# A change to a kernel

A Trainium2 kernel in Tile. Each change is traced through the code before it is run; then its result is given, and at the end why.

## The inputs

From the reference program:

~~~python
D_MODEL = 1024
BATCH = 1
SEQ = 1024
DEPTH = 2
GRID_W = 64
CTX_LEN = 256
N_EVEN = (DEPTH + 1) // 2
N_ODD = DEPTH // 2
LRU_W = D_MODEL // 2
LRU_HEADS = 8
LRU_HD = LRU_W // LRU_HEADS
LRU_C = 8.0
CONV_W = 4
CONV_LEFT = 2
FFT_W = D_MODEL - LRU_W
FFT_GROUPS = 8
FFT_GD = FFT_W // FFT_GROUPS
AB_IN = 2 * LRU_W + FFT_W
NA_HEADS = 16
NA_HD = D_MODEL // NA_HEADS
NA_KH = 8
NA_KW = 16
FFN_HIDDEN = -(-8 * D_MODEL // (3 * 256)) * 256
EPS = 1e-6
kernel_name = 'hybrid_rglru_fnet_natten_dit_block'
_drawn_inputs = setup_inputs
def setup_inputs(seed: int = 0) -> dict:
    key = jax.random.key(seed)
    ks = jax.random.split(key, 25)
    D, F = D_MODEL, FFN_HIDDEN
    u = jax.random.uniform(ks[20], (N_EVEN, 2, LRU_W), jnp.float32, minval=0.9, maxval=0.999)
    a0 = u ** (1.0 / LRU_C)
    return {
        'x': _normal(ks[0], (BATCH, SEQ, D), 1.0),
        'c': _normal(ks[1], (BATCH, D), 1.0),
        'ctx': _normal(ks[2], (BATCH, CTX_LEN, D), 1.0),
        'c_ctx': _normal(ks[3], (D,), 1.0),
        'w_mod': _normal(ks[4], (DEPTH, D, 6 * D), 0.5 * D ** -0.5),
        'b_mod': _normal(ks[5], (DEPTH, 6 * D), 0.02),
        'g_pre_mix': 1.0 + _normal(ks[6], (DEPTH, D), 0.02),
        'g_post_mix': 1.0 + _normal(ks[7], (DEPTH, D), 0.02),
        'g_pre_ffn': 1.0 + _normal(ks[8], (DEPTH, D), 0.02),
        'g_post_ffn': 1.0 + _normal(ks[9], (DEPTH, D), 0.02),
        'w_ffn_gate': _normal(ks[10], (DEPTH, D, F), D ** -0.5),
        'w_ffn_up': _normal(ks[11], (DEPTH, D, F), D ** -0.5),
        'w_ffn_down': _normal(ks[12], (DEPTH, F, D), F ** -0.5),
        'w_in_ab': _normal(ks[13], (N_EVEN, D, AB_IN), D ** -0.5),
        'conv_w': _normal(ks[14], (N_EVEN, CONV_W, LRU_W), CONV_W ** -0.5),
        'conv_b': _normal(ks[15], (N_EVEN, LRU_W), 0.02),
        'lru_w_a': _normal(ks[16], (N_EVEN, 2, LRU_HEADS, LRU_HD, LRU_HD), LRU_HD ** -0.5),
        'lru_b_a': _normal(ks[17], (N_EVEN, 2, LRU_W), 0.02),
        'lru_w_i': _normal(ks[18], (N_EVEN, 2, LRU_HEADS, LRU_HD, LRU_HD), LRU_HD ** -0.5),
        'lru_b_i': _normal(ks[19], (N_EVEN, 2, LRU_W), 0.02),
        'lru_lam': jnp.log(a0) - jnp.log1p(-a0),
        'w_out_ab': _normal(ks[21], (N_EVEN, LRU_W + FFT_W, D), (LRU_W + FFT_W) ** -0.5),
        'w_qkv_na': _normal(ks[22], (N_ODD, D, 3 * D), D ** -0.5),
        'rpb_na': _normal(ks[23], (N_ODD, NA_HEADS, 2 * NA_KH - 1, 2 * NA_KW - 1), 0.1),
        'w_out_na': _normal(ks[24], (N_ODD, D, D), D ** -0.5),
    }
def setup_inputs(seed=0):
    import zlib
    import numpy as np
    out = dict(_drawn_inputs(seed))
    spreads = {}
    factors = {'g_pre_mix': 6.827,
     'g_post_mix': 6.564,
     'g_pre_ffn': 5.192,
     'g_post_ffn': 7.08,
     'lru_b_a': 8.0,
     'lru_b_i': 8.0,
     'rpb_na': 8.0}
    for name, (base, spread) in spreads.items():
        noise = np.random.default_rng([zlib.crc32(name.encode()), seed]).standard_normal(out[name].shape)
        drawn = base * np.exp(spread * noise) if base else spread * noise
        out[name] = __import__('jax').numpy.asarray(drawn.astype(out[name].dtype))
    for name, factor in factors.items():
        out[name] = (out[name] * factor).astype(out[name].dtype)
    return out
~~~

## The kernel

This version passes the check below. Parts that the changes do not touch are left out, as marked.

~~~python
from contextlib import ExitStack
import numpy as np
import concourse.bass as bass
import concourse.tile as tile
from concourse import mybir
F32 = mybir.dt.float32
F32R = mybir.dt.float32r
BF16 = mybir.dt.bfloat16
AF = mybir.ActivationFunctionType
ALU = mybir.AluOpType
PSUM = bass.MemoryType.PSUM
DRAM = bass.MemoryType.DRAM
P = 128
D = 1024
T = 1024
L = 256
TT = T + L
KD = D // P
NF = 22
HEADS = 16
EPS = 1e-6
NEG = -1e30
SEQ = 'C1o N1o S0 D4 R0e R0o T2e H2e L2e T2o H2o L2o E0e E0o C0e N0e V3 A3'
PREP = 1
# ... lines 25 to 31 stand in the diff
DUS = (1, 2, 2, 1)
DU = 1
# ... lines 34 to 39 stand in the diff
MD = (2, 2)
NS = 10
NX = 4
DWD = 6
DX = (4, 1, 1)
KD1 = 2
KM = 0
DM = 0
PB = 1
# ... lines 49 to 51 left out
TS = 26
SBUF0, SBUF1 = 1, 2
BLOCKS = ((0, 1, 2, 3), (4, 5, 6, 7))
CTX = (-2, -1)
class Ahead:
    def __init__(self, loads, depth, ready=None):
        self.loads, self.depth, self.ready, self.got, self.at, self.done = list(loads), depth, ready, [], 0, 0
    def take(self):
        self.at += 1
        return self[self.at - 1]
    def __getitem__(self, i):
        if self.ready is None:
            self.load(i + self.depth + 1)
        else:
            self.load(i + 1)
            self.finish(i + self.ready + 1)
            self.load(i + self.depth + 1)
        return self.got[i]
    def load(self, n):
        while len(self.got) < min(n, len(self.loads)):
            self.got.append(self.loads[len(self.got)]())
    def run(self, n):
        for i in range(self.at, self.at + n):
            self[i]
        self.finish()
    def finish(self, n=None):
        n = len(self.got) if n is None else min(n, len(self.got))
        while self.done < n:
# ... lines 80 to 90 stand in the diff
        ps = kern.t(kern.pp, [P, 512], F32, "g")
        for q, x in enumerate(xs):
            kern.nc.tensor.transpose(ps[:, q * P:(q + 1) * P], x[:, k * P:(k + 1) * P], kern.ident)
        return ps
    def vectors(self, k):
        return self.kern.G[self.l][self.i][:, 0, k:k + 1], self.kern.mt[self.l][:, 3 * self.i, 0, k:k + 1]
    def modulated(self, ps, k, *dsts):
        scale, bias = self.vectors(k)
        for dst in dsts:
            self.kern.nc.scalar.activation(dst, ps, AF.Identity, bias=bias, scale=scale)
    def first(self, rows):
        for k in range(4):
            self.first_of(rows, k)
    def first_of(self, rows, k):
        kern = self.kern
        nc = kern.nc
        xs = [rows[m] for m in range(4)]
        r = kern.row()
# ... lines 109 to 111 left out
        scale, bias = self.vectors(k)
        u = self.unit("B11", k)
        nc.scalar.activation(c11, ps, AF.Copy, scale=scale)
        self.modulated(ps, k, u[:, 0])
        nc.vector.scalar_tensor_tensor(u[:, 1], c11, bias, u[:, 0].bitcast(F32), op0=ALU.add, op1=ALU.subtract)
        self.modulated(self.turned(xs, k + 4), k + 4, b21)
        u = self.unit("B21", k)
        kern.split(b21, u[:, 0], u[:, 1], "dve")
    def second(self, rows):
        kern = self.kern
        xs = [rows[m] for m in range(4, 8)]
        dve, pool = kern.nc.vector.tensor_tensor, kern.nc.gpsimd.tensor_tensor
        sub = ALU.subtract
        for k in range(4):
            r = self.row()
            b12, b22 = r[:, :512], r[:, 512:]
            u = self.unit("B22", k)
            self.modulated(self.turned(xs, k + 4), k + 4, b22, u[:, 0])
            dve(u[:, 1], b22, u[:, 0].bitcast(F32), op=sub)
            ps = self.turned(xs, k)
            self.modulated(ps, k, b12)
            c11, b21 = self.kept[k]
            r1, r2, r3, r4 = (kern.t(kern.yp, [P, 512], F32, "y", bufs=kern.ny) for _ in range(4))
            kern.nc.vector.scalar_tensor_tensor(r1, ps, self.vectors(k)[0], c11, op0=ALU.mult, op1=sub)
            pool(r3, b22, b12, op=sub)
            dve(r2, b22, r1, op=sub)
            pool(r4, b21, r2, op=sub)
            for n, r, e in (("T1", r1, dve), ("T2", r2, dve), ("T3", r3, pool), ("T4", r4, dve)):
                u = self.unit(n, k)
                kern.nc.scalar.activation(u[:, 0], r, AF.Copy)
                e(u[:, 1], r, u[:, 0].bitcast(F32), op=sub)
class Weights:
    def __init__(self, kern, l, cx):
        self.kern, self.l, self.at, self.extra = kern, l, 0 if cx else 512, None
    def tile(self, tag, n, dt=F32R):
        return self.kern.t(self.kern.uw, [P, 2, n], dt, tag)
    def load(self, f):
        kern = self.kern
        self.f = f
        pool = self.extra if f % 2 and self.extra else kern.uw
        self.raw = [kern.t(pool if n in EX else kern.uw, [P, 1024], F32, n) for n in ("rg", "ru")]
        for i in range(2):
            kern.nc.sync.dma_start(out=self.raw[i], in_=kern.a["w_gu"][self.l, f, i])
    def sums(self):
        rg, ru = self.raw
# ... lines 157 to 159 left out
        pool(rs[3], rg[:, h1], ru[:, h1], op=ALU.subtract)
        pool(rs[1], ru[:, h1], ru[:, h2], op=ALU.add)
        pool(rs[2], rs[1], rg[:, h1], op=ALU.subtract)
        pool(rs[4], rg[:, h2], rs[2], op=ALU.subtract)
    def gate(self):
        u = self.tile("ga", 1024)
        self.kern.split(self.raw[0], u[:, 0], u[:, 1])
        self.ga = u
# ... lines 168 to 172 left out
    def up(self):
        u, b = self.tile("up", 1024), self.at
# ... lines 175 to 177 left out
class Pairs(Weights):
    def load(self, j):
        kern = self.kern
        self.raw = [kern.t(kern.uw, [P, 1024], F32, n) for n in ("rg", "ru")]
        for i in range(2):
            kern.nc.sync.dma_start(out=self.raw[i], in_=kern.a["w_qk"][8 * i + j])
class PostNorm:
    def __init__(self, kern, ms, gains, src, store, fast=False):
        self.kern, self.ms, self.gains, self.src, self.put, self.fast = kern, ms, gains, src, store, fast
        self.ys, self.sss, self.xs = {}, {}, {}
    def load(self, tiles):
        for i in tiles:
            m = self.ms[i]
            x = self.xs[i] = self.kern.xrow(m)
            self.kern.nc.sync.dma_start(out=x, in_=self.src(m))
    def done(self, i, half, c, y=None):
        kern = self.kern
# ... lines 195 to 206 left out
        st = kern.t(kern.small, [P, 1], F32, "ss", bufs=8)
        nc.gpsimd.tensor_tensor(st, ss[:, 0:1], ss[:, 1:2], op=ALU.add)
        r = kern.rstd_of(st)
        x1, x2 = (x[:, 512 * h:512 * h + 512] for h in (1 - half, half))
# ... lines 211 to 213 left out
        add.tensor_tensor(x2, x2, y, op=ALU.add)
        self.put(m, x)
class Keep:
    def __init__(self, done):
        self.done = done
    def load(self, tiles):
        pass
class Kernel:
    def __init__(self, ctx, tc, a, out, dbg=None, stage=99):
        self.ctx, self.tc, self.nc, self.a, self.out = ctx, tc, tc.nc, a, out
        self.dbg = dbg or {}
        self.stage = stage
        self.uid = 0
        self.spl = []
    def pool(self, name, bufs=1, space=None, side=None, stack=None):
        kw = dict(name=name, bufs=bufs)
        if space is not None:
            kw["space"] = space
        if side is not None:
            kw["side"] = side
        if space is not DRAM:
            kw["reuse_waits"] = "tile"
        return (stack or self.ctx).enter_context(self.tc.tile_pool(**kw))
    def t(self, pool, shape, dt=F32, tag=None, bufs=None):
        self.uid += 1
        kw = {"name": f"{tag}_{self.uid}", "tag": tag}
        if bufs is not None:
            kw["bufs"] = bufs
        return pool.tile(list(shape), dt, **kw)
    def open_w(self):
        st = self.w_stack = ExitStack()
        self.wraw = self.pool("wraw", bufs=2, side="right", stack=st)
        self.wsp = self.pool("wsp", bufs=2, side="right", stack=st)
    def unit(self):
        return self.t(self.units, [P, 2, 512], F32R, "u")
    def raw(self):
        return self.t(self.raws, [P, 512], F32, "r")
    def row(self):
        return self.unit().bitcast(F32).rearrange("p q n -> p (q n)")
# ... lines 253 to 255 left out
    def split(self, src, hi, lo, eng="act"):
        nc = self.nc
        i = nc.scalar.activation(hi, src, AF.Copy) if eng == "act" else nc.vector.tensor_copy(hi, src)
        j = nc.vector.tensor_tensor(lo, src, hi.bitcast(F32), op=ALU.subtract)
        self.spl.append((i, j))
    def before(self, first, then):
        info = mybir.DependencyInfo(mybir.DependencyClass.NoSync, mybir.DependencyReason.DATA)
        self.tc.add_manual_dep(then.ins, first.ins.name, info, reason="issue order")
# ... lines 264 to 269 left out
    def wload(self, src, unit=None):
        raw = self.raw()
        self.nc.sync.dma_start(out=raw, in_=src)
        return lambda: self.halves(raw, unit)
    def halves(self, raw, unit=None):
# ... lines 275 to 292 left out
        self.mraw = self.pool("mraw", bufs=n, side="left", stack=self.mraw_stack)
    def setup(self):
        nc, a = self.nc, self.a
        self.t(self.pool("even", side="right"), [P, 8], F32, "even")
        cp = self.const = self.pool("const", side="left")
# ... lines 298 to 323 left out
        self.x2 = {m: self.t(self.dram, [P, D], F32, f"x2_{m}") for m in range(-2, 8)}
# ... lines 325 to 333 left out
        st = {}
# ... lines 335 to 347 left out
        st = {"acc": {}}
# ... lines 349 to 374 left out
    def mod_finish(self, l, g, ps, pp, tag):
        nc, a = self.nc, self.a
        bias = self.t(self.mraw, [P, 512], F32, "mraw")
        nc.sync.dma_start(out=bias, in_=a["bmod"][l, g])
        mr = self.t(self.modp, [P, 512], F32, f"mg{max(g, 1)}")
        nc.vector.tensor_tensor(mr, ps, bias, op=ALU.add)
# ... lines 381 to 383 left out
        src = tp.rearrange("p s (v kk r) -> p v kk s r", v=2, kk=2)
# ... lines 385 to 424 left out
    def mixer(self):
# ... lines 426 to 445 left out
        def unit(k, s):
            _, n, ms, w = segs[s]
            ps = self.t(tp, [P, 512], F32, "t")
            for i, m in enumerate(ms):
                nc.tensor.transpose(ps[:, i * P:(i + 1) * P], xt[m][:, k * P:(k + 1) * P], self.ident)
            u = hT[k, s]
            self.modulate_split(ps, 0, 0, k, ((0, n, w),), (hfp, "hf"), u[:, 0], u[:, 1])
        def quarter(q):
            st = {}
            def step(r):
# ... lines 456 to 459 left out
                for j in range(4):
                    k = 4 * r + j
                    raw = self.t(mrp, [P, 512], F32, "mraw")
                    src = a["w_mod"][0, k * P:(k + 1) * P, 0:2048].rearrange("p (v c) -> p v c", v=2)
# ... lines 464 to 466 left out
            def finish():
# ... lines 468 to 472 left out
                src = pt.rearrange("p (v i) (w r) -> p v i w r", v=2, w=2)
# ... lines 474 to 495 left out
        early = {i: [self.t(z0p, [P, 512], F32, "z", bufs=4) for _ in range(2)] for i in first}
# ... lines 497 to 623 left out
        def lru_unit(ct, d):
# ... lines 625 to 629 left out
            rg = self.t(lp, [P, TT], F32, "gt0")
# ... lines 631 to 680 left out
        mods = [f for g in (1, 2) for f in self.mod_steps(0, g, tp, "t")]
# ... lines 682 to 805 left out
    def tok_block(self, ntile, nk, act, post, mid=None, fillers=(), start=0, every=1, order=None, apart=0, then=None):
        us = Ahead([lambda k=k, half=half: act(k, half) for half in range(2) for k in range(nk)], self.du)
        def mm(ps, i, j, w):
            u = us[j][i // 4]
            c = slice(i % 4 * P, i % 4 * P + P)
            k = j % nk
            self.mm3(ps, (u[:, 0, c], u[:, 1, c]), (w[:, 0], w[:, 1]), k == 0, k == nk - 1)
        for half in range(2):
# ... lines 814 to 829 left out
            for n, i in enumerate(order or range(ntile)):
# ... lines 831 to 837 left out
                if then and half:
                    post.load(order[n + 2:n + 3])
                    if n in then:
                        then[n]()
    def out_proj0(self, store, mid_last, cxp, then):
# ... lines 843 to 845 left out
        def wload(bi, half, k):
            c = slice(512 * half, 512 * half + 512)
            if k < 4:
                return self.wload(a["w_out0"][k * P:(k + 1) * P, c])
            j = k - 4
            if bi and half:
                if j < 3:
                    last[j] = self.t(self.uw, [P, (1, 1, 2)[j], 2, 512], F32, ("rg", "ru", "ga")[j])
                r = last[min(j, 2)][:, j // 3]
            else:
                r = self.unit().bitcast(F32)
            ra, rb = r[:, 0], r[:, 1]
            nc.sync.dma_start(out=ra, in_=a["w_outf"][0, j * P:(j + 1) * P, c])
            nc.sync.dma_start(out=rb, in_=a["w_outf"][1, j * P:(j + 1) * P, c])
            nc.vector.scalar_tensor_tensor(ra, rb, self.fsgw[:, j:j + 1], ra, op0=ALU.mult, op1=ALU.add)
            return lambda: self.halves(ra, bi and half and (lambda: self.t(self.uw, [P, 2, 512], F32R, f"s{k - 3}")))
        self.ws = Ahead([lambda b=b, half=half, k=k: wload(b, half, k) for b in range(2) for half in range(2) for k in range(8)], DW, DS[0])
        for bi, ms in enumerate((BLOCKS[0], BLOCKS[1] + CTX)):
            units = {}
            def act(k, half):
                if k in units:
                    return units[k]
                y = self.y0[k]
                u = self.unit()
                src = y[:, L:TT].rearrange("p (r c) -> p c r", c=64)[:, 8 * ms[0]:8 * ms[0] + 32, :]
                dst = [u[:, q].rearrange("p (c r) -> p c r", r=16) for q in range(2)]
                self.split(src, dst[0], dst[1])
                units[k] = [u]
                if bi:
                    c = self.t(cxp, [P, 2, L], F32R, f"cx{k}")
                    self.split(y[:, :L], c[:, 0], c[:, 1])
                    units[k].append(c)
                return units[k]
            def src(m):
                return a["ctx"][(m + 2) * P:(m + 3) * P, :] if m < 0 else a["xcm"][m * P:(m + 1) * P, :]
            def mid():
                self.ws.finish()
                self.ystack.close()
                self.open_u()
                xc = self.t(self.uw, [P, 2, 1024], F32R, "up").bitcast(F32)
                self.xrow = lambda m: self.row() if m >= 0 else xc[:, m + 2]
                mid_last()
            post = PostNorm(self, ms, gg, src, store, FAST)
            self.tok_block(len(ms), 8, act, post, bi and mid or None, order=bi and (4, 5, 0, 1, 2, 3), apart=8, then=bi and then)
    def open_u(self):
        self.u_stack = ExitStack()
        self.uw = self.pool("uw", side="left", stack=self.u_stack)
        for n in "rg up s2 s3 s1 s4 ga ru".split():
            k = {"rg": 1024, "ru": 1024, "up": 2048, "ga": 2048}.get(n, 1024)
            self.t(self.uw, [P, k], F32, n)
    def open_main(self):
        st = self.main_stack = ExitStack()
        self.pp = self.pool("ps_main", bufs=4, space=PSUM, stack=st)
        self.u2 = ExitStack()
        self.units = self.pool("units", bufs=NU, side="right", stack=self.u2)
    def open_y(self, nx=0, side="left", ny=4):
        self.ny = ny
        st = self.y_stack = ExitStack()
        self.yp = self.pool("y", side=side, stack=st)
        if nx:
            xp = self.pool("x", bufs=nx, side=side, stack=st)
            self.xrow = lambda m: self.t(xp, [P, D], F32, "x")
        else:
            self.xrow = lambda m: self.row()
    def load_scale(self, ms, src):
        xs = {}
        for m in ms:
            x = xs[m] = self.row()
# ... lines 914 to 920 stand in the diff
        def turn(k):
# ... lines 922 to 928 stand in the diff
                + [lambda: load(CTX)] + [lambda k=k: turn(k) for k in range(KD)])
    def ffn_up(self, l, W, T, hd, cx=None, fillers=()):
        nc, pp = self.nc, self.pp
        st = ExitStack()
        tp = self.pool("ut", side="left", stack=st)
        if not cx:
            W.extra = self.pool("ux", side="left", stack=st)
        add, sub = ALU.add, ALU.subtract
        pool, dve = nc.gpsimd.tensor_tensor, nc.vector.tensor_tensor
# ... lines 938 to 945 left out
        def plain(w1, w2):
            ps = self.t(pp, [P, 512], F32, "d")
            for k in range(KD):
                u, at = W.u[w2 if k // 4 else w1]
                c = slice(at + k % 4 * P, at + k % 4 * P + P)
                self.mm3(ps[:, :L], (u[:, 0, c], u[:, 1, c]), (cx[k][:, 0], cx[k][:, 1]), k == 0, k == KD - 1)
            return ps[:, :L]
        late = lambda: None
        for f in range(NF):
            def keep(n, h, f=f):
                if cx:
# ... lines 957 to 960 left out
            more = f + 1 < NF
            if more:
                W.load(f + 1)
            p1 = self.t(tp, [P, 512], F32, "p1", bufs=PB if cx else 2)
            ha = self.t(tp, [P, 512], F32, "ha", bufs=PB if cx else 2)
            hb = self.t(tp, [P, 512], F32, "hb", bufs=1 if cx else 2)
            ua, ub = (self.t(tp, [P, 512], F32, n) for n in ("ua", "ub"))
            ps = prod("A11", "B11", "d")
            nc.scalar.activation(p1, ps, AF.Copy)
            ps = prod("A12", "B21", "d")
            dve(ha, ps, p1, op=add)
            late()
            nc.scalar.activation(ha, ha, AF.Silu)
            if cx:
                pg = plain("A11", "A12")
                hc = self.t(tp, [P, L], F32, "hc", bufs=2)
                nc.scalar.activation(hc, pg, AF.Silu)
# ... lines 978 to 982 left out
            p5 = prod("S1", "T1", "d")
            dve(ub, p5, ub, op=add)
# ... lines 985 to 988 left out
            dve(ua, ps, p1, op=add)
# ... lines 990 to 992 left out
            dve(hb, p5, ua, op=add)
            pool(hb, hb, ub, op=ALU.mult)
            if cx or f % 2:
# ... lines 996 to 1000 left out
            if not cx:
                if f % 2:
                    ha0, s3 = even
                    dve(s3, hb, s3, op=sub)
                    keep("S2", s3)
                    dve(ha0, s3, ha0, op=add)
# ... lines 1007 to 1009 left out
                def late(f=f, ha=ha, hb=hb, ub=ub, keep=keep):
                    if f % 2:
                        dve(ub, ha, s3, op=sub)
# ... lines 1013 to 1016 left out
            if cx:
                pu = plain("A21", "A22")
                dve(hc, pu, hc, op=ALU.mult)
                nc.sync.dma_start(out=hd[NF // 2 + f // 4][:, f % 4 * L:f % 4 * L + L], in_=hc)
            if more:
                W.up()
            if fillers:
                fillers.pop(0)()
        late()
# ... lines 1026 to 1054 stand in the diff
        wp = self.pool("wd", side="right", stack=st)
        up = self.pool("sp", bufs=NS, side="left", stack=st)
        cp = self.pool("c", side="left", stack=st)
        xp = self.pool("x", bufs=NX, side="left", stack=st)
        add, sub = ALU.add, ALU.subtract
        pool, dve = nc.gpsimd.tensor_tensor, nc.vector.tensor_tensor
        self.xrow = lambda m: self.t(xp, [P, D], F32, "x")
        unit, self.unit = self.unit, lambda: self.t(up, [P, 2, 512], F32R, "u")
        K = NF // 2
        w = {}
        def wload(r, c, k):
            u = w[r, c, k] = self.t(wp, [P, 512], F32, f"w{r}{c}{k}")
            o = (2 * k + r) * P
            nc.sync.dma_start(out=u, in_=self.a["w_down"][l, o:o + P, 512 * c:512 * c + 512])
# ... lines 1069 to 1072 left out
        def ahead(n):
            p, k = divmod(n, K)
            need = (n + 1, K + 2 * k + 2, 3 * K + k + 1)[p] if p < 3 else 4 * K
            while loads and 4 * K - len(loads) < need + DWD:
                wload(*loads.pop(0))
# ... lines 1078 to 1082 left out
        def wsplit(n):
            p, k = divmod(n, K)
            _, r, c = prods[p]
            return self.halves(w[r, c, k])
        xs = Ahead([lambda n=n: xload(n) for n in range(7 * K)], DX[0], DX[1])
        ws = Ahead([lambda n=n: wsplit(n) for n in range(7 * K)], DX[2])
        with self.tc.high_priority(HP):
            ahead(0)
            xs.load(DX[0])
            if HS:
                self.spl = []
                xs.finish(HS)
                ws.load(HS)
# ... lines 1096 to 1098 left out
        p1, c11, p5, u4 = ([self.t(cp, [P, 512], F32, f"{n}{i}") for i in range(4)] for n in ("p1", "c11", "p5", "u4"))
        gg = []
        posts = [PostNorm(self, ms, gg, src, store, True) for ms in BLOCKS]
        def combine(p, i, ps):
            if p == 0:
                nc.scalar.activation(p1[i], ps, AF.Copy)
            elif p == 1:
                dve(c11[i], ps, p1[i], op=add)
                posts[0].done(i, 0, c11[i], c11[i])
            elif p == 2:
                nc.scalar.activation(p5[i], ps, AF.Copy)
            elif p == 3:
                dve(p1[i], ps, p1[i], op=add)
                dve(u4[i], p1[i], p5[i], op=add)
# ... lines 1113 to 1115 left out
            elif p == 5:
                dve(p1[i], ps, p1[i], op=add)
                dve(p5[i], p1[i], p5[i], op=add)
                posts[1].done(i, 1, p5[i], p5[i])
            else:
                dve(p1[i], ps, p1[i], op=add)
                posts[1].done(i, 0, p1[i])
        def mm(ps, i, u, v, k):
            c = slice(i * P, i * P + P)
            self.mm3(ps, (u[:, 0, c], u[:, 1, c]), (v[:, 0], v[:, 1]), k == 0, k == K - 1)
        for p in range(7):
            ps = [self.t(pp, [P, 512], F32, "dg"[p % 2]) for _ in range(4)]
            n0 = p * K
            apart = KD1 if p == 6 else KM
            if p in (4, 6):
                posts[p // 6].load(range(4))
            kept = []
            for k in range(K):
                ahead(n0 + k)
                if n0 + k == 2:
                    gg.append(self.gain_rows(l, 2, 0, cp, pp, "g"))
                u, v = xs.take(), ws.take()
# ... lines 1138 to 1140 left out
                if k < K - apart:
                    for i in range(4):
                        mm(ps[i], i, u, v, k)
                else:
                    kept.append((u, v))
            for i in range(4):
                for z, (u, v) in enumerate(kept):
                    mm(ps[i], i, u, v, K - apart + z)
                combine(p, i, ps[i])
        st.close()
        self.unit = unit
    def value_loads(self, unit, s1):
# ... lines 1153 to 1155 left out
        def src(r, c, k):
            return w[(4 * r + k) * P:(4 * r + k + 1) * P, 2048 + 512 * c:2560 + 512 * c]
        def raw(r, c, k):
            u = self.raw()
            self.nc.sync.dma_start(out=u, in_=src(r, c, k))
            return u
        def later(u):
            return lambda: self.halves(u, unit)
        def sum1(k):
            a, b = raw(0, 1, k), raw(1, 1, k)
            pool(s1(k), a, b, op=add)
            return later(s1(k))
        def sum2(k):
            a = raw(0, 0, k)
            pool(s1(k), s1(k), a, op=sub)
            return later(s1(k))
        def sum4(k):
            a = raw(1, 0, k)
            pool(a, a, s1(k), op=sub)
            return later(a)
        def sum3(k):
# ... lines 1177 to 1190 stand in the diff
            v = c.rearrange("p (z c) -> p z c", c=64)
            nc.scalar.activation(hi, v, AF.Copy)
            nc.vector.tensor_tensor(lo, v, hi.bitcast(F32), op=ALU.subtract)
            nc.sync.dma_start(out=self.vd[:, m + 2, half].rearrange("p z c -> p (z c)"),
                              in_=u.bitcast(F32).rearrange("p z c -> p (z c)"))
        def mm(ps, u, w, start, stop):
            for i, p in enumerate(ps):
                c = slice(i * P, i * P + P)
                self.mm3(p, (u[:, 0, c], u[:, 1, c]), (w[:, 0], w[:, 1]), start, stop)
# ... lines 1200 to 1205 stand in the diff
                w = self.ws.take()
                mm(d, tb.u[("B11", "B21")[r], k], w, k == 0, k == 3)
                mm(g, cx[4 * r + k], w, r == 0 and k == 0, r == 1 and k == 3)
# ... lines 1209 to 1226 stand in the diff
                mm(ps, tb.u[name, k], self.ws.take(), k == 0, k == 3)
            return enumerate(ps)
        pool = nc.gpsimd.tensor_tensor
        for i, ps in product("g", "T1"):
            nc.scalar.activation(p5[i], ps, AF.Copy)
        u4 = [self.t(vp, [P, 512], F32, "y", bufs=self.ny) for _ in range(4)]
        for i, ps in product("d", "T2"):
            dve(p1[i], ps, p1[i], op=add)
            pool(u4[i], p1[i], p5[i], op=add)
        for i, ps in product("g", "B22"):
            dve(u4[i], ps, u4[i], op=add)
            put(4 + i, 0, u4[i])
        for i, ps in product("d", "T3"):
            dve(p1[i], ps, p1[i], op=add)
            pool(p5[i], p1[i], p5[i], op=add)
            put(4 + i, 1, p5[i])
        for i, ps in product("g", "T4"):
            dve(p1[i], ps, p1[i], op=add)
            put(i, 1, p1[i])
    def queries_and_keys(self, W, T, cx):
        nc, pp = self.nc, self.pp
        st = ExitStack()
        tp = self.pool("qt", side="left", stack=st)
        add = ALU.add
        pool, dve = nc.gpsimd.tensor_tensor, nc.vector.tensor_tensor
        def put(c, scale, dst):
            n = c.shape[-1]
            u = self.t(tp, [P, 2, 512], F32R, "qo", bufs=2)
            nc.scalar.activation(u[:, 0, :n], c, AF.Copy, scale=scale)
            nc.vector.scalar_tensor_tensor(u[:, 1, :n], c, scale, u[:, 0, :n].bitcast(F32), op0=ALU.mult, op1=ALU.subtract)
            nc.sync.dma_start(out=dst, in_=u[:, :, :n].bitcast(F32))
# ... lines 1258 to 1265 left out
        for j in range(8):
            q, kt = self.qd[j], self.kd[j]
            more = j < 7
            if more:
                W.load(j + 1)
            p1, ha, hb, ua, ub = (self.t(tp, [P, 512], F32, n) for n in ("p1", "ha", "hb", "ua", "ub"))
            ps = prod("A11", "B11", "d")
            nc.scalar.activation(p1, ps, AF.Copy)
            ps = prod("A12", "B21", "d")
            dve(ha, ps, p1, op=add)
            put(ha, 0.125, q[:, :, 0:512])
# ... lines 1277 to 1281 left out
            p5 = prod("S1", "T1", "d")
            dve(ub, p5, ub, op=add)
# ... lines 1284 to 1287 left out
            dve(ua, ps, p1, op=add)
            pool(ub, ub, ua, op=add)
            put(ub, 0.125, q[:, :, 512:])
            dve(ua, p7, ua, op=add)
            dve(hb, p5, ua, op=add)
            put(hb, 1.0, kt[:, :, L + 512:])
            ps = prod("A22", "T4", "g")
            dve(ua, ps, ua, op=add)
            put(ua, 1.0, kt[:, :, L:L + 512])
            ps = self.t(pp, [P, 512], F32, "d")
            for k in range(KD):
                u, at = W.u["A22" if k // 4 else "A21"]
                c = slice(at + k % 4 * P, at + k % 4 * P + P)
                self.mm3(ps[:, :L], (u[:, 0, c], u[:, 1, c]), (cx[k][:, 0], cx[k][:, 1]), k == 0, k == KD - 1)
            put(ps[:, :L], 1.0, kt[:, :, 0:L])
            if more:
                W.up()
        st.close()
    def attention(self):
        nc, a = self.nc, self.a
        st = ExitStack()
        def pin(i):
            self.tc.keep_in_program_order(i)
            return i
        self.kst = ExitStack()
        op_ = self.pool("oT", side="left", stack=self.kst)
        self.oT = [self.t(op_, [P, T], F32, f"oT{j}") for j in range(8)]
        sps = self.pool("ps_s", bufs=1, space=PSUM, stack=st)
# ... lines 1316 to 1322 stand in the diff
        for b in bint:
            nc.gpsimd.memset(b[:, 0:256], 0.0)
            nc.gpsimd.memset(b[:, 640:896], 0.0)
        nc.gpsimd.memset(bedge[0][:, 256:512], 0.0)
        nc.gpsimd.memset(bedge[1][:, 0:256], 0.0)
        sc = self.t(sps, [P, 1536], F32, "s")
        pts = []
        for i in range(2):
            pt = [self.t(ptp, [P, 6, 256], F32R, f"pt{i}{q}") for q in range(2)]
# ... lines 1332 to 1336 left out
        def prep(h):
# ... lines 1338 to 1340 left out
            kt = self.t(kd, [P, TT], F32, "kd")
            qt = self.t(qd, [P, 2, T], F32, "qd")
            for e in range(2):
                nc.sync.dma_start(out=kt[64 * e:64 * e + 64, :], in_=self.kd[j][own, e, :])
                nc.sync.dma_start(out=qt[64 * e:64 * e + 64, :, :], in_=self.qd[j][own, :, :])
# ... lines 1346 to 1355 left out
        def scores(n):
            h, i = divmod(n, 8)
            kt, qt, _ = heads[h]
            def local(i, at):
                ta, tb = max(i - 1, 0), min(i + 1, 7)
                nl = (tb - ta + 1) * P
                at = at - nl if at == 512 else at
                for q in range(2):
                    pin(nc.tensor.matmul(sc[:, at:at + nl], qt[:, q, i * P:(i + 1) * P], kt[:, L + ta * P:L + ta * P + nl],
                                     start=(q == 0), stop=(q == 1)))
            local(i, 512)
            for e in range(2):
                for q in range(2):
                    pin(nc.tensor.matmul(sc[:, 512 + L * e:512 + L * e + L], qt[:, q, (i + e) * P:(i + e + 1) * P], kt[:, 0:L],
                                     start=(q == 0), stop=(q == 1)))
            local(i + 1, 1024)
        live, pt_of, pos = {}, {}, {}
        def max_of(n):
# ... lines 1374 to 1378 left out
            w = nl + L
            ps = sc[:, 512 - nl:512 + L] if i % 2 == 0 else sc[:, 768:1024 + nl]
            bias = bedge[0] if i == 0 else bedge[1] if i == 7 else bi[:, 256:896] if i % 2 == 0 else bi[:, 0:640]
# ... lines 1382 to 1384 left out
            pin(nc.vector.tensor_tensor_reduce(out=s[:, :w], in0=ps, in1=bias[:, :w], op0=ALU.add, op1=ALU.min, scale=-1.0,
                                               scalar=3e38, accum_out=mx))
            live[n] = (s[:, :w], mx, sm, nl)
        def exp_of(n):
            s, mx, sm, _ = live[n]
            pin(nc.scalar.activation(s, s, AF.Exp, scale=-1.0, bias=mx, accum_out=sm))
# ... lines 1391 to 1393 left out
        def normal_of(n):
            s, _, sm, nl = live[n]
            pin(nc.gpsimd.tensor_tensor(s, s, sm.to_broadcast([P, nl + L]), op=ALU.mult))
        def turn(n):
            h, i = divmod(n, 8)
            pb, half = divmod(i, 2)
            pt = pt_of[n // 2] = pts[n // 2 % 2]
            s, _, _, nl = live.pop(n)
            tp = self.t(tps, [P, 5, P], F32, "pt")
            cx = [nl, nl + P] if half == 0 else [0, P]
            loc = [q * P + (L if half else 0) for q in range(nl // P)]
            if half == 0 and nl == 384:
                order, i0 = loc[0:1] + cx + loc[1:], 0
            else:
                order, i0 = cx + loc, 1
# ... lines 1409 to 1428 left out
        def rows(p):
# ... lines 1430 to 1441 left out
        def add(p):
            own, _ = rows(p)
# ... lines 1444 to 1462 left out
        st.close()
    def out_proj1(self, src, store, mid_last, then):
        gg = [self.gain_rows(1, 1, 0, self.yp, self.pp, "g")]
        self.ws = Ahead(self.wrows(self.a["w_out1"], 0, 8) * 2, DW, DS[2])
        for bi, ms in enumerate(BLOCKS):
            units = {}
            def act(k, half, ms=ms, units=units):
                if k not in units:
                    u = self.unit()
                    units[k] = [u]
                    self.split(self.oT[k][:, ms[0] * P:ms[0] * P + 512], u[:, 0], u[:, 1])
                return units[k]
            self.tok_block(len(ms), 8, act, PostNorm(self, ms, gg, src, store, FAST),
                           mid_last if bi else None, order=bi and range(4), apart=8, then=bi and then)
    def run(self):
# ... lines 1478 to 1480 left out
        self.raws = self.pool("raws", bufs=NR, side="right")
        self.open_main()
        cst = ExitStack()
        cp = self.pool("cx", side="right", stack=cst)
        self.open_y(side="right", ny=6)
        x1, x2, x3 = (lambda m: self.x1[m]), (lambda m: self.x2[m]), (lambda m: self.x3[m])
        cx, rows = [], {}
        def normed(m, apart=False):
            x = rows[m]
            if apart:
                rows[m] = self.row()
            self.norm_scale(x, rows[m])
        def first0():
            self.ws.run(8)
            for m in range(4):
                normed(m)
            tb.first(rows)
        def then0():
            W.load(0)
            W.sums()
            W.gate()
        def ctx0():
            for m in CTX:
                self.norm_scale(rows[m], rows[m])
            for k in range(KD):
                ps = self.t(self.pp, [P, 512], F32, "g")
                for z, m in enumerate(CTX):
                    nc.tensor.transpose(ps[:, z * P:(z + 1) * P], rows[m][:, k * P:(k + 1) * P], self.ident)
                u = self.t(cp, [P, 2, L], F32R, f"cx{k}")
                self.modulate_split(ps, 0, 1, k, ((0, L, 1),), (self.yp, "y"), u[:, 0], u[:, 1])
                cx.append(u)
        def store1(m, x):
            nc.sync.dma_start(out=self.x1[m], in_=x)
            rows[m] = x
        tb = Blocks(self, 0)
        W = Weights(self, 0, True)
        self.du = DUS[0]
        self.out_proj0(store1, first0, cp, {0: then0, 1: ctx0, 2: lambda: normed(4), 3: lambda: normed(5), 4: lambda: normed(6)})
        normed(7, True)
        W.splits()
        W.up()
        tb.second(rows)
        self.y_stack.close()
        hd = [self.t(self.dram, [P, 2, T], F32, f"hd{i}") for i in range(NF // 2)]
        hd += [self.t(self.dram, [P, 4 * L], F32, f"hc{i}") for i in range((NF + 3) // 4)]
        self.open_mraw(2)
        mods = [f for g in range(3) for f in self.mod_steps_dve(1, g, self.pp, "g", (0, 1) if g == 0 else (0,))]
        self.ffn_up(0, W, tb, hd, cx, mods[:9])
# ... lines 1529 to 1539 stand in the diff
        cx = []
        self.vd = self.t(self.dram, [P, 10, 2, 4, 256], F32, "vd")
        self.qd = [self.t(self.dram, [P, 2, T], F32, f"qd{j}") for j in range(8)]
        self.kd = [self.t(self.dram, [P, 2, TT], F32, f"kd{j}") for j in range(8)]
        def store2(m, x):
            nc.sync.dma_start(out=self.x2[m], in_=x)
# ... lines 1546 to 1553 stand in the diff
        s1 = {}
        def s1_of(k):
# ... lines 1556 to 1576 stand in the diff
        W.gate()
        W.splits()
        W.up()
        self.queries_and_keys(W, tb, cx)
# ... lines 1581 to 1586 stand in the diff
        self.open_y(6, side="right")
        tb = Blocks(self, 1)
        W = Weights(self, 1, False)
        rows.clear()
        def mid2():
            self.ws.run(8)
            for m in range(4):
                normed(m)
            tb.first(rows)
            self.kst.close()
            self.open_u()
        def then2():
            W.load(0)
            W.sums()
            W.gate()
        def store3(m, x):
            getattr(nc, STQ).dma_start(out=self.x3[m], in_=x)
            rows[m] = x
        self.du = DUS[2]
        self.out_proj1(x2, store3, mid2, {0: lambda: (then2(), normed(4)), 1: lambda: normed(5), 2: lambda: normed(6)})
        normed(7, True)
        W.splits()
        W.up()
        tb.second(rows)
        self.y_stack.close()
        hd = {(n, i): self.t(self.dram, [P, 2, 512], F32, f"h{n}{i}") for n in ("A11", "A12", "A22", "S1", "S2", "S3", "S4")
              for i in range((NF + 3) // 4)}
        self.ffn_up(1, W, tb, hd, None)
        self.u_stack.close()
        self.u2.close()
# ... lines 1617 to 1619 left out
        self.main_stack.close()
def dft_tables():
    def cs(n, rows, cols, scale):
        m = (np.arange(rows)[:, None] * np.arange(cols)[None, :]) % n
        ang = 2.0 * np.pi * m / n
        return (np.cos(ang) * scale).astype(np.float32), (np.sin(ang) * scale).astype(np.float32)
    cx, sx = cs(1024, 512, 512, 1.0 / 256.0)
# ... lines 1627 to 1632 left out
    return cx, sx, cc, sc, xd
def fourier_order():
    return [(g, j, True) for g in range(8) for j in range(33)] + [(g, j, False) for g in range(8) for j in range(1, 32)]
def prep(x, c, ctx, c_ctx, w_mod, b_mod, g_pre_mix, g_post_mix, g_pre_ffn, g_post_ffn, w_ffn_gate, w_ffn_up, w_ffn_down,
# ... lines 1637 to 1642 left out
    o["cc"] = np.stack([np.asarray(c)[0], np.asarray(c_ctx)]).reshape(2, KD, P).transpose(2, 1, 0)
# ... lines 1644 to 1655 left out
    o["gpre"] = np.stack([np.asarray(g_pre_mix), np.asarray(g_pre_ffn)], 1).reshape(2, 2, KD, P).transpose(3, 0, 1, 2)
# ... lines 1657 to 1667 left out
    cp = np.concatenate([np.asarray(conv_w)[0], np.asarray(conv_b)], 0)
# ... lines 1669 to 1682 left out
    order = fourier_order()
# ... lines 1684 to 1737 left out
~~~

## The check

Each version is built for the chip and then run in the instruction-level simulator with its race detector on. The run must end, and the outputs must be finite and agree with the reference within bounds. A version can fail by a data race, a semaphore race, a deadlock, NaN or inf, wrong values, a read of memory that it has not written, or a refusal by the build. The simulator fills memory that was never written with NaN and refuses most reads of bytes that still belong to an earlier tile. Tile gives a tile its slot at its first write; tiles of one tag take their slots in the order in which the code first writes them, while other ready work may be reordered; a deadlock over slots is found when the kernel is built.

## Change 1, to the kernel above

~~~diff
--- before.py
+++ after.py
@@ -25,7 +25,7 @@
 HIPRI = 600
 SBUFS = 6
 ORDER = 'qd kd bias s ot vd pt'
-ASIDE = 'left'
+ASIDE = ("qd", "kd", "bias")
 NU = 28
 DW = 4
 DS = (1, 2, 1, 1)
@@ -34,6 +34,7 @@
 DH = 2
 NR = 4
 KL = 8
+KL0 = 3
 EX = ("ru",)
 HP = 600
 HS = 1
@@ -80,11 +81,11 @@
             self.got[self.done] = self.got[self.done]()
             self.done += 1
 class Blocks:
-    def __init__(self, kern, l, i=1, row=None):
+    def __init__(self, kern, l, i=1, row=None, early=None):
         self.kern, self.l, self.i, self.u, self.kept = kern, l, i, {}, []
-        self.row = row or kern.row
+        self.row, self.early = row or kern.row, early or kern.unit
     def unit(self, name, k):
-        u = self.u[name, k] = self.kern.unit()
+        u = self.u[name, k] = self.early() if name in ("B11", "B21") else self.kern.unit()
         return u
     def turned(self, xs, k):
         kern = self.kern
@@ -914,7 +915,7 @@
             self.nc.sync.dma_start(out=x, in_=src(m))
             self.norm_scale(x, x)
         return xs
-    def turn_steps(self, tb, rows, src, cx, cp):
+    def turn_steps(self, tb, rows, src, cx, vp):
         nc = self.nc
         def load(ms):
             rows.update(self.load_scale(ms, src))
@@ -922,7 +923,7 @@
             ps = self.t(self.pp, [P, 512], F32, "g")
             for z, m in enumerate(CTX):
                 nc.tensor.transpose(ps[:, z * P:(z + 1) * P], rows[m][:, k * P:(k + 1) * P], self.ident)
-            u = self.t(cp, [P, 2, L], F32R, f"cx{k}")
+            u = self.t(vp["cx"], [P, 2, L], F32R, f"cx{k}")
             self.modulate_split(ps, 1, 0, k, ((0, L, 1),), None, u[:, 0], u[:, 1])
             cx.append(u)
         return ([lambda: load(BLOCKS[0])] + [lambda k=k: tb.first_of(rows, k) for k in range(4)]
@@ -1026,29 +1027,30 @@
         st.close()
     def ffn_down(self, l, blocks, hd, src, store, gg, fillers=((), ()), start=(0, 0), every=(1, 1), between=None):
         def load(b, i):
-            h = self.unit().bitcast(F32)
+            h = self.hunit().bitcast(F32) if b == 0 else self.unit().bitcast(F32)
             self.nc.sync.dma_start(out=h, in_=hd[i][:, :, 512 * b:512 * b + 512])
             return h
         def loadc(i):
-            h = self.row()
+            h = self.hunit("c", 2).bitcast(F32).rearrange("p q n -> p (q n)")
             n = min(4, NF - 4 * i) * L
             self.nc.sync.dma_start(out=h[:, :n], in_=hd[NF // 2 + i][:, :n])
             return h
-        h = Ahead([lambda b=b, i=i: load(b, i) for b in range(2) for i in range(NF // 2)], DH)
-        hc = Ahead([lambda i=i: loadc(i) for i in range((NF + 3) // 4)], 1)
+        nc4 = (NF + 3) // 4
+        h = Ahead([lambda b=b, i=i: load(b, i) for b in range(2) for _ in range(2) for i in range(NF // 2)], DH)
+        hc = Ahead([lambda i=i: loadc(i) for _ in range(2) for i in range(nc4)], 1)
         for b, ms in enumerate(blocks):
             if b and between:
                 between()
             def act(k, half, b=b, ms=ms):
                 u = [self.unit()]
                 with self.tc.issue_after(self.last[0].ins) if b + half + k == 0 else ExitStack():
-                    self.split(h[NF // 2 * b + k // 2][:, k % 2], u[0][:, 0], u[0][:, 1])
+                    self.split(h[NF // 2 * (2 * b + half) + k // 2][:, k % 2], u[0][:, 0], u[0][:, 1])
                 if len(ms) > 4:
                     u.append(self.unit())
-                    self.split(hc[k // 4][:, k % 4 * L:k % 4 * L + L], u[1][:, 0, :L], u[1][:, 1, :L])
+                    self.split(hc[nc4 * half + k // 4][:, k % 4 * L:k % 4 * L + L], u[1][:, 0, :L], u[1][:, 1, :L])
                 return u
             self.tok_block(len(ms), NF, act, PostNorm(self, ms, gg, src, store, b == 1 and l == 1), None, fillers[b], start[b], every[b],
-                           order=b and l and range(4), apart=KL)
+                           order=b and range(4), apart=KL if l else KL0)
     def ffn_down1(self, l, hd, src, store):
         nc, pp = self.nc, self.pp
         st = ExitStack()
@@ -1177,14 +1179,14 @@
             a, b = raw(0, 0, k), raw(0, 1, k)
             pool(a, a, b, op=sub)
             return later(a)
-        plain = [lambda r=r, c=c, k=k: self.wload(src(r, c, k), unit) for c in range(2) for r in range(2) for k in range(4)]
+        plain = [lambda r=r, c=c, k=k: self.wload(src(r, c, k), unit) for c in (1, 0) for r in range(2) for k in range(4)]
         sums = [lambda f=f, k=k: f(k) for f in (sum1, sum2, sum4, sum3) for k in range(4)]
         return plain + sums + [lambda k=k: self.wload(src(1, 1, k), unit) for k in range(4)]
     def values_of(self, vp, tb, rows, cx):
         nc, pp = self.nc, self.pp
         dve = nc.vector.tensor_tensor
         add = ALU.add
-        p1, p5 = ([self.t(vp, [P, 512], F32, f"{n}{i}") for i in range(4)] for n in ("p", "q"))
+        p5, p1 = ([self.t(vp, [P, 512], F32, f"{n}{i}") for i in range(4)] for n in ("q", "p"))
         def put(m, half, c):
             u = self.t(vp, [P, 2, 512], F32R, "vo", bufs=2).rearrange("p q (z c) -> p (q z) c", c=P)
             hi, lo = u[:, :, :64], u[:, :, 64:]
@@ -1200,6 +1202,12 @@
         def banks(tag, n=4):
             return [self.t(pp, [P, 512], F32, tag) for _ in range(n)]
         g = banks("g", 2)
+        for k in range(KD):
+            mm(g, cx[k], self.ws.take(), k == 0, k == KD - 1)
+        for i, m in enumerate(CTX):
+            put(m, 1, g[i])
+        tb.second(rows)
+        g = banks("g", 2)
         for r in range(2):
             d = banks("d")
             for k in range(4):
@@ -1209,18 +1217,12 @@
             if r == 0:
                 for i in range(4):
                     nc.scalar.activation(p1[i], d[i], AF.Copy)
-                tb.second(rows)
         for i in range(4):
             c = self.t(vp, [P, 512], F32, "y", bufs=self.ny)
             dve(c, d[i], p1[i], op=add)
             put(i, 0, c)
         for i, m in enumerate(CTX):
             put(m, 0, g[i])
-        g = banks("g", 2)
-        for k in range(KD):
-            mm(g, cx[k], self.ws.take(), k == 0, k == KD - 1)
-        for i, m in enumerate(CTX):
-            put(m, 1, g[i])
         def product(tag, name):
             ps = banks(tag)
             for k in range(4):
@@ -1316,7 +1318,7 @@
         tps = self.pool("ps_pt", bufs=2, space=PSUM, stack=st)
         ops = self.pool("ps_o", bufs=1, space=PSUM, stack=st)
         size = {"qd": 2, "kd": 2, "ot": 2, "vd": 2, "s": SBUFS}
-        pools = {n: self.pool(n, bufs=size.get(n, 1), side=ASIDE, stack=st) for n in ORDER.split()}
+        pools = {n: self.pool(n, bufs=size.get(n, 1), side="right" if n in ASIDE else "left", stack=st) for n in ORDER.split()}
         ptp, vd, bp, sp, ot, kd, qd = (pools[n] for n in ("pt", "vd", "bias", "s", "ot", "kd", "qd"))
         bint = [self.t(bp, [P, 896], F32, f"bi{i}") for i in range(2)]
         bedge = [self.t(bp, [P, 512], F32, f"be{e}") for e in range(2)]
@@ -1529,11 +1531,15 @@
         self.mraw_stack.close()
         self.u_stack.close()
         cst.close()
+        self.u2.close()
+        fst = ExitStack()
+        early = self.pool("early", bufs=8, side="right", stack=fst)
+        self.u2 = ExitStack()
+        self.units = self.pool("units", bufs=NU - 8, side="right", stack=self.u2)
         self.open_y(6, ny=6)
         self.open_mraw()
         gg = [self.gain_rows(0, 2, w, self.yp, self.pp, "g") for w in range(2)]
         cst = ExitStack()
-        cp = self.pool("cxq", side="right", stack=cst)
         vst = ExitStack()
         vp = {}
         rows.clear()
@@ -1546,8 +1552,13 @@
             if m >= 4:
                 rows[m] = self.row()
                 self.norm_scale(x, rows[m])
+        hst = ExitStack()
+        hp = self.pool("hrow", side="left", stack=hst)
+        self.hunit = lambda tag="h", n=3: self.t(hp, [P, 2, 512], F32R, tag, n)
         def between():
+            hst.close()
             self.mraw_stack.close()
+            vp["cx"] = self.pool("cxq", side="right", stack=cst)
             vp["u"] = self.pool("vu", bufs=4, side="right", stack=vst)
         def vrow():
             return self.t(vp["v"], [P, 1024], F32, "s1", bufs=2)
@@ -1556,21 +1567,24 @@
             if k // 2 not in s1:
                 s1[k // 2] = vrow()
             return s1[k // 2][:, 512 * (k % 2):512 * (k % 2) + 512]
-        tb = Blocks(self, 1, 0, vrow)
+        tb = Blocks(self, 1, 0, vrow, lambda: self.t(early, [P, 2, 512], F32R, "u"))
         down = self.wrows(self.a["w_down"][0], 0, NF)
         self.ws = Ahead(down * 2 + self.value_loads(lambda: self.t(vp["u"], [P, 2, 512], F32R, "u"), s1_of), DW, DS[1])
         self.du = DUS[1]
         self.ffn_down(0, (BLOCKS[0] + CTX, BLOCKS[1]), hd, x1, store2, gg,
-                      (mods[9:], self.turn_steps(tb, rows, x2, cx, cp)), (0, TS), (2, 1), between)
+                      (mods[9:], self.turn_steps(tb, rows, x2, cx, vp)), (0, TS), (2, 1), between)
         self.y_stack.close()
         self.u_stack = ExitStack()
         vp["v"] = self.yp = self.pool("v", side="left", stack=self.u_stack)
         vrow()
+        self.t(vp["v"], [P, 512], F32, "y", bufs=self.ny)
         self.values_of(vp["v"], tb, rows, cx)
         self.u_stack.close()
         vst.close()
         self.u_stack = ExitStack()
         self.uw = self.pool("uq", side="left", stack=self.u_stack)
+        for n in "rg ru ga s4 s1 s3 s2 up".split():
+            self.t(self.uw, [P, 2048 if n in ("ga", "up") else 1024], F32, n)
         W = Pairs(self, 1, True)
         W.load(0)
         W.sums()
@@ -1581,6 +1595,7 @@
         self.u_stack.close()
         cst.close()
         self.u2.close()
+        fst.close()
         self.main_stack.close()
         self.attention()
         self.open_main()
~~~

### Trace

1. The hunks, in order.
 - `ASIDE` becomes a tuple of pool names, and `KL0 = 3` is added.
 - `Blocks` takes `early`, which serves B11 and B21.
 - `turn_steps` takes the dict `vp` and uses `vp["cx"]`.
 - `ffn_down` loads `h` twice per block and `hc` twice in block 0. Block 0 loads come from `hunit` (tags "h" with 3 slots and "c" with 2). `order` and `apart` change for l = 0.
 - `value_loads` visits c as (1, 0), and the q/p tiles are named in the other order.
 - `values_of` does the context half 1 first, then `tb.second`, then the r loop.
 - Attention pools qd, kd and bias go to the right side.
 - `run` reopens units as 8 early + 20 and adds "hrow". It opens "cxq" in `between` and reserves "y" and the uq tags. `fst` closes after `u2`.

2. Pool stacking. On the right side "raws" lies under "units", and the old "cx" lies above units. `cst.close()` comes just before the new `self.u2.close()`, so units is on top when it closes. Then come early, units, cxq and vu. Closing runs `vst`, `cst`, `u2`, `fst`, the exact reverse. On the left, y, x, mraw and hrow open in that order. `between` closes `hst` before `mraw_stack`, and `y_stack` closes later. Both sides are last in, first out.

3. Does anything live in the old units pool past its close? `rows.clear()` follows, `x1` is read back from DRAM, and the layer 0 blocks end with `ffn_up`. The bodies of `mod_steps_dve` are left out, so whether they hold a unit cannot be seen. No printed line does.

4. Indices of `h`. The list is b, repeat, i: 2·2·11 = 44 entries. `NF // 2 * (2 * b + half) + k // 2` gives 0 for b=0, half=0, k=0; 21 for b=0, half=1, k=21; 22 for b=1, half=0, k=0; and 43 at the end. Entry 11 is repeat 1 with i=0, which is the right data. `hc`: 6·half + k//4 runs 0..11 over 12 entries, and only block 0 has more than 4 tiles. `loadc(5)` fills n = 2·256 columns, and k = 20, 21 read columns 0..511.

5. Slots of "h" and "c". `h[i]` with depth 2 loads through i+2, so i, i+1 and i+2 are live in 3 slots. Entry i+2 reuses the slot of i−1, whose last reader (k = 2i−1) was written earlier. `hc` with depth 1 has i and i+1 live in 2 slots. Near the end of block 0, `h[21]` loads 22 and 23, and these have b = 1, so they come from `self.unit()`. No hrow tile is therefore needed after `hst.close()`. Tile orders reuse of that region.

6. Early pool. `first_of` asks for B11 and B21 once per k, for 4 values of k: 8 tiles in 8 slots. B22 and T1..T4 go to `kern.unit`. `self.early` for the other `Blocks` is `kern.unit`, so they keep their source.

7. Can 20 units starve in block 1? Fillers start at 26: load of 4 rows at 26, `first_of` at 27..30, context at 31, turns at 32..39. At step 30 there are 4 rows, 4 kept rows, 3 activation units (du = 2), 3 weight units (ready 2) and up to 3 `h`: 17. At the end of the block there are 4 kept, 4 stored rows (m ≥ 4), 3 activations and 3 weights held by `apart` = 3: 14. At the turn between the halves the activations are 3, weights 3 and `h` 3: 9. All fit. In block 0 `order` is 0, and the activations are pairs: 6 + 3 + 2. Even with `apart` applied it would be 6 + 5 + 2 = 13.

8. Can `tb.second` starve? By k = 3, 15 units from earlier k are live and stay live for `queries_and_keys`. Rows 4..7 add 4 and the kept row of k = 3 adds 1, which is 20. The B22 unit would be the 21st. Its first write is the second activation of `modulated`. Does any release need that write? The last row readers are the transposes of `self.turned(xs, k)`. They need only the rows, the identity and a "g" bank, and "g" has 4 slots. The next "g" tile does not need the previous one drained. Those transposes are ready work that may go ahead, and they free 4 units. The four T units of k = 3 are then written in the code after r1 and r4, which read the kept row. The final count is B22 4 + T 16 = 20, exactly the pool. The old code had 8 more slots and 8 B tiles in them, so the arithmetic is identical. No cycle forms.

9. Weight order in `values_of`. `plain` entries 0..7 are c = 1, rows (4r+k), taken by `cx[k]` for k 0..7 and put as half 1. Entries 8..15 are c = 0, taken by r, k for B11/B21 and `cx[4 * r + k]` and put as half 0. The sums follow with T1, T2, B22, T3 and T4 unchanged. The operands match.

10. "s1" has 2 slots shared by `second` and `s1_of`. Taking entry 7 loads through entry 11, and `sum1` is entry 16, first loaded at take 12 inside r = 1. All four `second` rows are thus written first and die per k. The two s1 tiles follow. `vp["v"]` exists by then, and at the end of `ffn_down` only entries 0..3 are loaded. Their halves use `vp["u"]`, set in `between`. `vp["cx"]` is also set there, before step 32.

11. PSUM. Context uses 2 "g" banks, drained by `put`. `second` rotates "g". Then 2 "g" and 4 "d" accumulate. In r = 1 the four "d" banks wait for the r = 0 copies into `p1`. After `second` nothing in "g" waits on a later "g". Eight banks in total, with no shared bank.

12. Space. early 32 KiB + units 80 KiB equals the old 112 KiB. hrow adds 5·4 = 20 KiB in block 0, while cxq (16 KiB) leaves that phase: net 4 KiB there. Block 1 carries cxq 16 + vu 16 with hrow and mraw gone, as before. The default size of mraw and the constants are left out, so the total cannot be formed. The uq reservations have the sizes of `W.tile`: 1024 words for s1..s4, rg and ru, and 2048 for ga and up. The "y" reservation equals its later use.

13. `order=b and range(4)` with `apart` = 3: the using lines of `tok_block` are left out. `out_proj1` passes the same form, and 4 tiles match `range(4)`. `then` is None, so no slicing of post loads occurs.

14. Attention. Each pool gets "right" or "left", and `st` closes in reverse order. The total bytes are the same as before, and oT stays lowest of these on the left.

15. Weighing. The riskiest new access is the B22 unit at k = 3 against 20 slots; the independent transposes of `self.turned(xs, k)` close it. What remains open is the unseen byte total in block 0 and unseen lines of `tok_block`. The forecast is a pass.

Verdict before the run: it passes the check (chance of passing: 82 in 100).

### Result

The version passed the check. It also gave the right result on a Trainium2 chip.

## Why change 1 passed

A near version deadlocked:

~~~text
DeadlockException: Deadlock detected!
Tile u_1503_8590 (needed by I-8591, InstDMACopy from kernel.py::1031) is waiting for a slot of tag 'u' of pool 'hrow' (bufs=5); all of that tag's slots are held by u_1494_8568, u_1495_8570, u_1496_8572, u_1498_8577, u_1499_8579.
Tile r_1561_8865 (needed by I-8866, InstDMACopy from kernel.py::273) is waiting for a slot of tag 'r' of pool 'raws' (bufs=4); all of that tag's slots are held by r_1532_8716, r_1536_8745, r_1547_8791, r_1551_8820.
[cut]
~~~

From that version to this one:

~~~diff
--- before.py
+++ after.py
@@ -1032,10 +1032,11 @@
             return h
         def loadc(i):
-            h = self.hunit().bitcast(F32).rearrange("p q n -> p (q n)")
+            h = self.hunit("c", 2).bitcast(F32).rearrange("p q n -> p (q n)")
             n = min(4, NF - 4 * i) * L
             self.nc.sync.dma_start(out=h[:, :n], in_=hd[NF // 2 + i][:, :n])
             return h
-        h = Ahead([lambda b=b, i=i: load(b, i) for b in range(2) for i in range(NF // 2)], DH)
-        hc = Ahead([lambda i=i: loadc(i) for i in range((NF + 3) // 4)], 1)
+        nc4 = (NF + 3) // 4
+        h = Ahead([lambda b=b, i=i: load(b, i) for b in range(2) for _ in range(2) for i in range(NF // 2)], DH)
+        hc = Ahead([lambda i=i: loadc(i) for _ in range(2) for i in range(nc4)], 1)
         for b, ms in enumerate(blocks):
             if b and between:
@@ -1044,8 +1045,8 @@
                 u = [self.unit()]
                 with self.tc.issue_after(self.last[0].ins) if b + half + k == 0 else ExitStack():
-                    self.split(h[NF // 2 * b + k // 2][:, k % 2], u[0][:, 0], u[0][:, 1])
+                    self.split(h[NF // 2 * (2 * b + half) + k // 2][:, k % 2], u[0][:, 0], u[0][:, 1])
                 if len(ms) > 4:
                     u.append(self.unit())
-                    self.split(hc[k // 4][:, k % 4 * L:k % 4 * L + L], u[1][:, 0, :L], u[1][:, 1, :L])
+                    self.split(hc[nc4 * half + k // 4][:, k % 4 * L:k % 4 * L + L], u[1][:, 0, :L], u[1][:, 1, :L])
                 return u
             self.tok_block(len(ms), NF, act, PostNorm(self, ms, gg, src, store, b == 1 and l == 1), None, fillers[b], start[b], every[b],
@@ -1553,6 +1554,6 @@
                 self.norm_scale(x, rows[m])
         hst = ExitStack()
-        hp = self.pool("hrow", bufs=5, side="left", stack=hst)
-        self.hunit = lambda: self.t(hp, [P, 2, 512], F32R, "u")
+        hp = self.pool("hrow", side="left", stack=hst)
+        self.hunit = lambda tag="h", n=3: self.t(hp, [P, 2, 512], F32R, tag, n)
         def between():
             hst.close()
~~~

The easiest place to break was the move of the hidden rows from the 28-slot `units` pool into the small `hrow` pool. `tok_block` calls `act` for both halves, with k from 0 to 21 in each, and both halves read the same hidden data.

In the near version, `h[NF // 2 * b + k // 2]` and `hc[k // 4]` return the same tiles in half 1. Block 0 therefore keeps 11 + 6 = 17 tiles for a second reading, in one tag with `bufs=5`. The message shows five holders of tag 'u' in 'hrow' and a sixth tile wanted by the DMA of `load`. These are likely h entries 0 to 2, hc entries 0 and 1, then h entry 3. The wait on 'raws' is likely a consequence.

The passing version loads again for half 1 with `for _ in range(2)` and reads `2 * b + half` and `nc4 * half`. Each tile then has readers in one half only. `h[i]` loads through i + 2, so three slots of "h" are enough; `hc` loads through i + 1, so two slots of "c" are enough. Before change 1, 28 unit slots had room for the 17 retained tiles.

The deciding rule comes from the code and the message: a slot is freed only after the last access of its tile, here its last reader.

The trace in hindsight. The forecast was right. Steps 4 and 5 decided it: 44 and 12 entries, the indices per half, and three and two live tiles recount correctly. The final step ranked the B22 unit in 20 slots as the riskiest access, while the near run failed at `hrow`, which step 5 had already closed. One detail of step 5 is false: `h[20]` already loads entry 22, and `h[21]` loads only entry 23. Both have b = 1 and come from `self.unit()`, so the conclusion of the step holds. Step 3 rested partly on the unprinted `mod_steps_dve`, step 12 on unprinted sizes, and step 13 on unprinted lines of `tok_block`. The result settles those doubts for this build: the pools fit, no lost unit appears, and `range(4)` is accepted. The count of 20 in step 8 also recounts, as 15 + 4 + 1 before B22 and 4 + 16 at the end.

To carry over. When preloaded tiles move from a large shared pool into a small one, check whether a later pass indexes the same tiles again. If it does, count every tile kept for that pass, or confirm that the list reloads per pass and that lookahead plus one fits each tag's slots.
